# A change to a kernel

A Trainium2 kernel in Tile. Each change is traced through the code before it is run; then its result is given, and at the end why.

## The inputs

From the reference program:

~~~python
D_MODEL = 1024
BATCH = 1
SEQ = 256
DEPTH = 2
N_MIXERS = 2
N_SSM_LAYERS = (DEPTH + 1) // 2
N_ATTN_LAYERS = DEPTH // 2
SSM_WIDTH = D_MODEL
SSM_GROUP = 16
SSM_GROUPS = SSM_WIDTH // SSM_GROUP
SSM_STATE = 64
DT_MIN = 1e-3
DT_MAX = 1e-1
HEAD_DIM = 128
N_HEADS = D_MODEL // HEAD_DIM
ATTN_WIDTH = N_HEADS * HEAD_DIM
ROT_DIM = HEAD_DIM // 4
ROPE_THETA = 500000.0
MOBA_BLOCK = 256
MOBA_TOPK = 3
Q_CHUNK = 128
NORM_EPS = 1e-6
MLA_HEADS = 8
MLA_NOPE = 64
MLA_ROPE = 32
MLA_V = 64
MLA_Q_RANK = 256
MLA_KV_RANK = 128
Q_BLOCK = 128
CONV_CH = 512
CONV_WIDTH = 31
RET_HEADS = 4
RET_DK = 128
RET_DV = 256
RET_CHUNK = 128
FFN_HIDDEN = -(-8 * D_MODEL // (3 * 256)) * 256
N_BRANCH = 3
ROPE_BASE = 10000.0
EPS = 1e-6
IN_SPLITS = (MLA_Q_RANK, MLA_KV_RANK, MLA_ROPE, 2 * CONV_CH,
             RET_HEADS * RET_DK, RET_HEADS * RET_DK, RET_HEADS * RET_DV, RET_HEADS * RET_DV,
             N_BRANCH * D_MODEL)
_drawn_inputs = setup_inputs
def setup_inputs(seed=0):
    out = dict(first_inputs(seed))
    for name, value in second_inputs(seed + 1).items():
        if name != "x":
            out[name + "_2"] = value
    return out
def setup_inputs(seed=0):
    import zlib
    import numpy as np
    out = dict(_drawn_inputs(seed))
    spreads = {}
    factors = {'norm_g': 3.538,
     'ssm_a_re': 43.493,
     'ssm_b_glu': 8.0,
     'attn_q_gain': 8.0,
     'attn_k_gain': 8.0,
     'ln_ffn_post_2': 16.783,
     'mla_q_norm_2': 21.819,
     'mla_kv_norm_2': 8.0,
     'conv_ln_g_2': 22.512,
     'conv_ln_b_2': 23.856,
     'ret_gn_g_2': 27.552,
     'ln_mix_post_2': 8.0,
     'ln_ffn_pre_2': 3.658,
     'conv_b_dw_2': 8.0,
     'ret_decay_logits_2': 29.72}
    for name, (base, spread) in spreads.items():
        noise = np.random.default_rng([zlib.crc32(name.encode()), seed]).standard_normal(out[name].shape)
        drawn = base * np.exp(spread * noise) if base else spread * noise
        out[name] = __import__('jax').numpy.asarray(drawn.astype(out[name].dtype))
    for name, factor in factors.items():
        out[name] = (out[name] * factor).astype(out[name].dtype)
    return out
~~~

## The kernel

This version passes the check below. Parts that the changes do not touch are left out, as marked.

~~~python
from contextlib import ExitStack
from collections import deque
import itertools
import math
import numpy as np
import concourse.bass as bass
import concourse.tile as tile
from concourse import mybir
F32 = mybir.dt.float32
F32R = mybir.dt.float32r
I32 = mybir.dt.int32
AF = mybir.ActivationFunctionType
ALU = mybir.AluOpType
AX = mybir.AxisListType
PSUM = bass.MemoryType.PSUM
DRAM = bass.MemoryType.DRAM
EPS = 1e-6
TAPS = 3
AHEAD = 4
EARLY = 3
ORDER = "k1 z1 q0 k0 v0 z0 q1 v1".split()
RATES = [1, 1, 1, 1, 1, 1, 2, 2]
C = 512
KT = 2
TWO_PI_HI, TWO_PI_MID, TWO_PI_LO = 6.28125, 0.0019350051879882812, 3.019916050561733e-07
MAGIC = 12582912.0
def col_layout():
    off, n = {}, 0
    for name, w in (("norm_g", 16), ("mix_pre", 16), ("ffn_pre", 16), ("mcg", 6),
                    ("dw", 248), ("dwb", 8), ("cln_g", 8), ("cln_b", 8), ("b_glu", 8), ("d", 8)):
        off[name] = n
        n += w
    return off, n
def row_layout():
    off, n = {}, 0
    for name, w in (("q_gain", 128), ("k_gain", 128), ("decay", 16), ("inv_m", 16), ("inv_r", 64)):
        off[name] = n
        n += w
    return off, n
COL, NCOL = col_layout()
ROW, NROW = row_layout()
class Net:
    def __init__(self, ctx, tc, I):
        self.tc, self.nc, self.I = tc, tc.nc, I
        nc = self.nc
        pool = lambda name, bufs, **k: ctx.enter_context(tc.tile_pool(name=name, bufs=bufs, **k))
# ... lines 47 to 55 left out
        self.load_after = self.split_after = self.wi = None
        self.n = 0
    def stage(self, pages, temps, raws=0, halves=0):
        if getattr(self, "ctx0", None):
            self.ctx0.close()
        self.ctx0 = ExitStack()
        self.temps = temps
        self.wn, self.more = {}, {"raw": raws, "hi": halves, "lo": halves}
        self.bp = self.ctx0.enter_context(self.tc.tile_pool(name=self.nm("bp"), bufs=pages))
        self.sp = self.ctx0.enter_context(self.tc.tile_pool(name=self.nm("sp"), bufs=2))
    def xpage(self):
        return [self.xp.tile([128, 1024], F32, tag="x", name=self.nm("x")) for _ in range(2)]
    def nm(self, s):
        self.n += 1
        return f"{s}_{self.n}"
    def page(self, shape, name, dt=F32):
        assert int(np.prod(shape[1:])) <= 1024, shape
        return self.bp.tile(shape, dt, tag="q4", name=self.nm(name))
    def tmp(self, shape, tag, bufs=None, dt=F32):
        n = int(np.prod(shape[1:]))
        assert n <= 512, shape
        if n > 32:
            tag, bufs = "pg", self.temps
        elif n <= 8:
            tag, bufs = "t8", 32
        else:
            tag, bufs = "t32", 16
        return self.sp.tile(shape, dt, tag=tag, name=self.nm(tag), **({"bufs": bufs} if bufs else {}))
    def small(self):
        return self.sm.tile([128, C], F32, tag="sm", name=self.nm("sm"))
    def acc(self):
        return self.mm.tile([128, C], F32, tag="mm", name=self.nm("mm"))
    def pump(self):
        self.drain(self.soon)
        for _ in range(self.rate):
            if self.fill:
                self.fill.popleft()()
        for _ in range(self.rate2):
            if self.fill2:
                (self.fill2.popleft() or (lambda: None))()
    def drain(self, q):
        while q:
            q.popleft()()
# ... lines 99 to 112 left out
    def wbuf(self, tag):
        i = self.wn[tag] = self.wn.get(tag, -1) + 1
        more = self.more.get(tag, 0)
        pool, bufs = (self.wp, 4) if i % (4 + more) < 4 else (self.sp, more)
        return pool.tile([128, KT, C], F32 if tag == "raw" else F32R, tag=tag, name=self.nm(tag), bufs=bufs)
    def wtile(self, src, kn, nn, pre=True):
        if pre and self.pre:
            return self.pre.popleft()
        nc = self.nc
        raw, hi, lo = (self.wbuf(t) for t in ("raw", "hi", "lo"))
        r, h, l = raw[:, :kn, :nn], hi[:, :kn, :nn], lo[:, :kn, :nn]
        with self.tc.issue_after(self.load_after.ins) if self.load_after else ExitStack():
            nc.sync.dma_start(r, src.rearrange("(k p) n -> p k n", p=128))
        after = self.split_after
        if self.wi is not None:
            if self.wi >= EARLY:
                after = None, self.pn_split[1]
            self.wi += 1
            if self.wi == 12:
                self.wi = None
        with self.tc.issue_after(after[0].ins) if after and after[0] else ExitStack():
            nc.scalar.activation(h, r, AF.Copy)
        with self.tc.issue_after(after[1].ins) if after else ExitStack():
            self.last_lo = nc.vector.tensor_tensor(l, r, h.bitcast(F32), op=ALU.subtract)
        return hi, lo
    def mm3(self, out, xh, xl, wh, wl, first, last):
        nc = self.nc
        nc.tensor.matmul(out, xh, wh, start=first, stop=False)
        nc.tensor.matmul(out, xh, wl, start=False, stop=False)
        nc.tensor.matmul(out, xl, wh, start=False, stop=last)
    def gemm(self, xs, W, c0, ncols, evac, pts=None):
        KB = len(xs)
        pts = [self.acc(), self.acc()]
        for k0 in range(0, KB, KT):
# ... lines 147 to 157 left out
    def split(self, dh, dl, src, scale=None):
        nc = self.nc
        if scale is None:
            nc.scalar.activation(dh, src, AF.Copy)
            nc.vector.tensor_tensor(dl, src, dh.bitcast(F32), op=ALU.subtract)
        else:
            a = nc.scalar.activation(dh, src, AF.Copy if isinstance(scale, float) else AF.Identity, scale=scale)
            self.last_split = a, nc.vector.scalar_tensor_tensor(dl, src, scale, dh.bitcast(F32), op0=ALU.mult, op1=ALU.subtract)
    def transposed(self, t, row, pages, nb, gains=None, scale=None):
# ... lines 167 to 181 left out
    def pages(self, nb, name="xT"):
        return [(self.page([128, min(4, nb - b), 256], name + "h", F32R), self.page([128, min(4, nb - b), 256], name + "l", F32R))
                for b in range(0, nb, 4)]
    def blocks(self, pages):
        return [(h[:, b, :], l[:, b, :]) for h, l in pages for b in range(h.shape[1])]
# ... lines 187 to 205 left out
    def out_rows(self, xs, W, x, post, out=None):
        nc = self.nc
        KB = len(xs)
# ... lines 209 to 211 left out
        pts = [[self.acc(), self.acc()] for _ in range(2)]
        late = deque()
        def product(t, n, k0, kn, hi, lo):
            s = slice(t * 128, t * 128 + 128)
            for k in range(kn):
                xh, xl = xs[k0 + k]
                self.mm3(pts[t][n], xh[:, s], xl[:, s], hi[:, k, :], lo[:, k, :], k0 + k == 0, k0 + k == KB - 1)
        tiles = [(k0, n) for k0 in range(0, KB, KT) for n in range(2)]
        for i, (k0, n) in enumerate(tiles):
# ... lines 221 to 253 left out
    def rsqrt1(self, v):
        nc = self.nc
        ts, stt = nc.vector.tensor_scalar, nc.vector.scalar_tensor_tensor
        y, w, u, z, w2, r = (self.tmp([128, 1], "r1") for _ in range(6))
        ts(y.bitcast(I32), v.bitcast(I32), -0.5, 1597463007.0, op0=ALU.mult, op1=ALU.add)
        stt(w, y, v, y, op0=ALU.mult, op1=ALU.mult)
        stt(u, w, -10.0 / 3, w, op0=ALU.add, op1=ALU.mult)
        stt(z, u, 5.0, y, op0=ALU.add, op1=ALU.mult)
        stt(w2, z, v, z, op0=ALU.mult, op1=ALU.mult)
        stt(r, w2, -64.0 / 3, z, op0=ALU.add, op1=ALU.mult)
        return r
    def brow(self, src, n, tag):
        t = self.page([128, n], tag)
        self.nc.scalar.dma_start(t, src.to_broadcast([128, n]) if src.shape[0] == 1 else src)
        return t
    def consts(self):
        nc, I = self.nc, self.I
        first = self.cp.tile([128, 232], F32, name="first")
        nc.scalar.dma_start(first, I["c_first"])
        self.ident, self.g0, self.prm = first[:, :128], first[:, 128:136], first[:, 136:]
        self.col = self.cp.tile([128, NCOL], F32, name="colp")
        nc.scalar.dma_start(self.col, I["c_cols"])
    def consts2(self):
        nc, I = self.nc, self.I
        self.row = self.sp.tile([128, NROW], F32, tag="rowp", name="rowp", bufs=1)
        nc.scalar.dma_start(self.row, I["c_rows"].to_broadcast([128, NROW]))
        self.mask = self.sp.tile([128, 128], F32, tag="mask", name="mask", bufs=1)
        nc.scalar.dma_start(self.mask, I["c_mask"])
        self.rope1 = self.sp.tile([128, 2, 2, 16], F32, tag="rope1", name="rope1", bufs=1)
        nc.scalar.dma_start(self.rope1, I["c_rope1"])
    def colp(self, name, i, w):
        o = COL[name] + i * w
        return self.col[:, o:o + w]
    def rowp(self, name, w):
        o = ROW[name]
        return self.row[:, o:o + w]
    def sincos(self, out_c, out_s, ang, tag, after=None):
        nc = self.nc
        sh = list(ang.shape)
# ... lines 293 to 307 left out
    def tables2(self):
        nc, I = self.nc, self.I
        late = lambda: self.tc.issue_after(self.last_lo.ins)
        pos_i = self.sp.tile([128, 2], I32, tag="pos_i", name="pos_i", bufs=1)
        nc.scalar.dma_start(pos_i, I["positions_2"].rearrange("b (t p) -> p (b t)", p=128))
        pos = self.sp.tile([128, 2], F32, tag="pos", name="pos", bufs=1)
# ... lines 314 to 316 left out
        self.cs = self.sp.tile([128, 2, 2, 80], F32, tag="cs", name="cs", bufs=1)
# ... lines 318 to 338 left out
        self.lg = self.sp.tile([128, 16], F32, tag="lg", name="lg", bufs=1)
# ... lines 340 to 344 left out
        self.dist = self.sp.tile([128, 2, 2, 256], F32, tag="dist", name="dist", bufs=1)
# ... lines 346 to 350 left out
    def raw_tiles(self, W, c0, ncols, KB):
        return [W[k0 * 128:(k0 + KT) * 128, c0 + n0:c0 + n0 + C] for k0 in range(0, KB, KT) for n0 in range(0, ncols, C)]
    def load_raw(self):
        tag = ("raw", "hi", "lo")[self.raw_n % 3]
        self.raw_n += 1
        raw = self.wbuf(tag).bitcast(F32)
        self.nc.sync.dma_start(raw, self.todo.popleft().rearrange("(k p) n -> p k n", p=128))
        self.pre.append(raw)
    def gemm_raw(self, xs, ncols, evac, after=None):
        nc = self.nc
        pts = [self.acc() for _ in range(ncols // 256)]
        tiles = [(k0, n0) for k0 in range(0, len(xs), KT) for n0 in range(0, ncols, C)]
        def tile(k0, n0):
            def go(after=after):
                raw = self.pre.popleft()
                for b in range(4):
                    o = pts[n0 // 256 + b // 2][:, (b % 2) * 256:(b % 2) * 256 + 256]
                    for k in range(KT):
                        with self.tc.issue_after(after.ins) if after else ExitStack():
                            self.last_raw = nc.tensor.matmul(o, raw[:, k, b * 128:b * 128 + 128], xs[k0 + k], start=k0 + k == 0 and b % 2 == 0,
                                                             stop=k0 + k == len(xs) - 1, skip_group_check=True)
                if self.todo:
                    self.load_raw()
                self.pump()
                if (k0, n0) == tiles[-1]:
                    for b in range(ncols // 128):
                        evac(b, pts[b // 2][:, (b % 2) * 256:(b % 2) * 256 + 256])
            return go
        return [tile(*t) for t in tiles]
    def gemm_t(self, xs, W, c0, ncols, evac, order=None):
        KB = len(xs)
        nc = self.nc
        order = order or range(0, KB, KT)
        pts = [self.acc() for _ in range(ncols // 256)]
        for k0 in order:
            for n0 in range(0, ncols, C):
                hi, lo = self.wtile(W[k0 * 128:(k0 + KT) * 128, c0 + n0:c0 + n0 + C], KT, C)
                for b in range(4):
                    o = pts[n0 // 256 + b // 2][:, (b % 2) * 256:(b % 2) * 256 + 256]
                    for k in range(KT):
                        xh, xl = xs[k0 + k]
                        wh, wl = hi[:, k, b * 128:b * 128 + 128], lo[:, k, b * 128:b * 128 + 128]
                        first, last = k0 == order[0] and k == 0, k0 == order[-1] and k == KT - 1
                        nc.tensor.matmul(o, wh, xh, start=first and b % 2 == 0, stop=False, skip_group_check=True)
                        nc.tensor.matmul(o, wh, xl, start=False, stop=False, skip_group_check=True)
                        nc.tensor.matmul(o, wl, xh, start=False, stop=last, skip_group_check=True)
                self.pump()
        for b in range(ncols // 128):
            evac(b, pts[b // 2][:, (b % 2) * 256:(b % 2) * 256 + 256])
    def s5_params(self):
        nc = self.nc
# ... lines 402 to 404 left out
        mk = lambda n, k=1: self.sp.tile([128, k, 32], F32, tag="s5" + n, name="s5" + n, bufs=1)
# ... lines 406 to 426 left out
        pw = self.sp.tile([128, 3, 32, 5], F32, tag="s5pw", name="s5pw", bufs=1)
# ... lines 428 to 430 left out
        def neg(k, n):
            ts(pw[:, 0, :, k:k + n], pw[:, 2, :, k:k + n], -1.0, None, op0=ALU.mult)
        def times(out, a, n, re, im):
            sh = [128, 2, 32, n]
            m = [self.sp.tile(sh, F32, tag="s5m%d" % n, name=self.nm("s5m"), bufs=2) for _ in range(2)]
            tt(m[0], a[:, 1:3], re[:, None].to_broadcast(sh), op=ALU.mult)
            tt(m[1], a[:, 0:2], im[:, None].to_broadcast(sh), op=ALU.mult)
            tt(out, m[0], m[1], op=ALU.add)
        neg(1, 1)
        bc = lambda a, n: a.to_broadcast([128, 32, n])
        ts(nr, pw[:, 1, :, 1], -1.0, None, op0=ALU.add)
        for k, n in ((1, 1), (2, 2)):
            times(pw[:, 1:3, :, k + 1:k + 1 + n], pw[:, :, :, 1:1 + n], n, bc(pw[:, 1, :, k:k + 1], n), bc(pw[:, 2, :, k:k + 1], n))
            neg(k + 1, n)
        ni = pw[:, 2, :, 1]
# ... lines 446 to 452 left out
        pf = self.sp.tile([128, 2, 32, 4], F32, tag="s5pf", name="s5pf", bufs=1)
        times(pf, pw[:, :, :, 0:4], 4, bc(t1[:, 0, :, None], 4), bc(t1[:, 1, :, None], 4))
        ps = [self.sp.tile([128, 32, 4], F32, tag="s5ps", name="s5ps", bufs=2) for _ in range(2)]
        tt(ps[0], pf[:, 0], pf[:, 1], op=ALU.add)
        tt(ps[1], pw[:, 1, :, 1:5], pw[:, 2, :, 1:5], op=ALU.add)
        self.Pf, self.Pc = (pf[:, 0], pf[:, 1], ps[0]), (pw[:, 1, :, 1:5], pw[:, 2, :, 1:5], ps[1])
        self.a8 = self.sp.tile([128, 2, 64], F32, tag="s5a8", name="s5a8", bufs=1)
        self.Q = self.sp.tile([128, 3, 16, 32], F32, tag="s5Q", name="s5Q", bufs=1)
        for o in range(2):
            nc.scalar.activation(self.a8[:, o].rearrange("p (r a) -> p r a", r=2), pw[:, 1 - o:3 - o, :, 4], AF.Copy)
        nc.scalar.activation(self.Q[:, :, 0, :], pw[:, :, :, 4], AF.Copy)
        yield
    def s5_x(self, src, name):
        x = self.page([128, 2, 32, 16], name)
        self.nc.vector.tensor_tensor(x[:, 0], src[:, 1], src[:, 0], op=ALU.subtract)
        self.nc.vector.scalar_tensor_tensor(x[:, 1], src[:, 0], -1.0, src[:, 1], op0=ALU.mult, op1=ALU.subtract)
        return x
    def s5_pows(self):
        v, Q = self.nc.vector, self.Q
        for n in (1, 2, 4, 8):
            sh = [128, 2, n, 32]
            m = [self.sp.tile([128, 512], F32, tag="s5pr", name=self.nm("s5q"), bufs=2)[:, :64 * n].rearrange("p (o k a) -> p o k a", o=2, k=n)
                 for _ in range(2)]
            for i in range(2):
                for o in range(2):
                    v.tensor_tensor(m[i][:, o], Q[:, 1 - i + o, 0:n], Q[:, 1 + i, n - 1:n, :].to_broadcast([128, n, 32]), op=ALU.mult)
            v.tensor_tensor(Q[:, 1:3, n:2 * n], m[0], m[1], op=ALU.add)
            v.tensor_scalar(Q[:, 0, n:2 * n], Q[:, 2, n:2 * n], -1.0, None, op0=ALU.mult)
    def cprod(self, q, P, Z, Zx):
        s = slice(8 * q, 8 * q + 8)
        sh = [128, 8, 4, 16]
        pw = lambda a: a[:, s, :, None].to_broadcast(sh)
        zz = lambda a: a[:, s, None, :].to_broadcast(sh)
        k = [self.sp.tile(sh, F32, tag="cmv", name=self.nm("cm"), bufs=3) for _ in range(3)]
        tt = self.nc.vector.tensor_tensor
        tt(k[0], pw(P[2]), zz(Z[:, 0]), op=ALU.mult)
        tt(k[2], pw(P[1]), zz(Zx[:, 1]), op=ALU.mult)
        tt(k[1], pw(P[0]), zz(Zx[:, 0]), op=ALU.mult)
        return k
    def s5_w(self, q):
        k = self.cprod(q, self.Pf, self.bc[0], self.Bx)
        w = [self.ws[:, q, i] for i in range(2)]
        for i in range(2):
            self.nc.vector.tensor_tensor(w[i].rearrange("p a b -> p (a b)"), k[0].rearrange("p a b c -> p (a b c)"),
                                         k[2 - i].rearrange("p a b c -> p (a b c)"), op=ALU.add)
        return w
    def s5_wt(self, W, q, w, after):
        nc = self.nc
        for i in range(2):
            pt = self.small()
            with self.tc.issue_after(after.ins):
                for j in range(4):
                    nc.tensor.transpose(pt[:, j * 128:(j + 1) * 128], w[i][:, j], self.ident)
            nc.scalar.activation(W[i][q // 2][:, 4 * (q % 2):4 * (q % 2) + 4], pt.rearrange("p (j n) -> p j n", j=4), AF.Copy)
    def s5_c(self, cab, q):
        k = self.cprod(q, self.Pc, self.bc[1], self.Cx)
        s = slice(8 * (q % 2), 8 * (q % 2) + 8)
        for i in range(2):
            self.nc.scalar.activation(cab[i][q // 2][:, s, 0], self.bc[1][:, i, 8 * q:8 * q + 8], AF.Copy)
            self.last_c = self.nc.vector.tensor_tensor(cab[i][q // 2][:, s, 1:5], k[0], k[2 - i], op=ALU.add)
    def s5(self, x_in):
        nc, I = self.nc, self.I
        tt = nc.vector.tensor_tensor
        s5p = self.ctx0.enter_context(self.tc.tile_pool(name="s5p", bufs=1))
        dp = self.ctx0.enter_context(self.tc.tile_pool(name="s5d", bufs=1, space=DRAM))
        ud = dp.tile([1024, 256], F32, name="s5ud")
        kd = dp.tile([1024, 112], F32, name="s5kd")
        yd = dp.tile([1024, 256], F32, name="s5yd")
        x = self.xpage()
        for t in range(2):
            nc.sync.dma_start(x[t], x_in[t * 128:(t + 1) * 128, :])
        warm = self.sp.tile([128, 1], F32, tag="warm", name="warm", bufs=1)
        nc.gpsimd.memset(warm, 0.0)
# ... lines 526 to 528 left out
        self.todo = deque(self.raw_tiles(Win, 0, C, 8) + self.raw_tiles(Win, C, C, 8) + self.raw_tiles(Win, 2 * C, C, 8) + self.raw_tiles(Win, 3 * C, C, 8))
        self.bc = [self.page([128, 2, 32, 16], "s5bc") for _ in range(2)]
        for i in range(12):
            self.load_raw()
            if i in (0, 2):
                nc.sync.dma_start(self.bc[i // 2].rearrange("p r q c -> p (r q c)"), I["c_s5"][:, i // 2 * 1024:(i // 2 + 1) * 1024])
        hT = [self.page([128, 4, 256], "s5x") for _ in range(2)]
        xr = [self.page([128, 1024], "s5xr") for _ in range(2)]
# ... lines 537 to 546 left out
        for b in range(0, 8, 2):
            pt = self.small()
            for i in range(2):
                for t in range(2):
                    nc.tensor.transpose(pt[:, i * 256 + t * 128:i * 256 + t * 128 + 128], xr[t][:, (b + i) * 128:(b + i + 1) * 128], self.ident)
            for i in range(2):
                last = nc.scalar.activation(hT[(b + i) // 4][:, (b + i) % 4], pt[:, i * 256:(i + 1) * 256], AF.Identity, scale=g0[:, b + i:b + i + 1])
            if b == 0:
                with self.tc.issue_after(last.ins):
                    sincos()
        next(params)
        xs = [h[:, b] for h in hT for b in range(4)]
        zs = [self.xp.tile([128, 4, 256], F32, tag="x", name=self.nm("s5z")) for _ in range(2)]
        def ev_u(b, p):
            d = self.tmp([128, 4, 64], "s5u")
            nc.scalar.activation(d, p.rearrange("p (j t) -> p t j", t=4), AF.Copy)
            nc.sync.dma_start(ud[b * 128:(b + 1) * 128, :], d.rearrange("p t j -> p (t j)"))
        def ev_z(b, p):
            nc.scalar.activation(zs[b // 4][:, b % 4], p, AF.Copy)
        Bd = [self.page([128, 32, 32], "s5Bd") for _ in range(2)]
        zp = self.sp.tile([128, 48], F32, tag="s5zt", name="s5zt", bufs=1)
# ... lines 568 to 571 left out
        U = s5p.tile([128, 16, 2, 64], F32, name="s5U")
        uv = ud.rearrange("(q n c) (t j) -> q t c n j", q=2, c=16, t=4)
        nc.scalar.dma_start(kv[:, :, 0:48], zp[:, None, :].to_broadcast([128, 8, 48]))
        self.Bx = self.s5_x(self.bc[0], "s5Bx")
        self.ws = s5p.tile([128, 4 * 17 * 64], F32, tag="s5X", name="s5w")[:, :4096].rearrange("p (q i a b) -> p q i a b", q=4, i=2, a=4)
        ws = [self.s5_w(q) for q in range(4)]
        self.Cx = self.s5_x(self.bc[1], "s5Cx")
        cab = [[self.sp.tile([128, 16, 5, 16], F32, tag="s5cab", name=self.nm("s5cab"), bufs=4) for _ in range(2)] for _ in range(2)]
        for q in range(4):
            self.s5_c(cab, q)
        m16 = self.sp.tile([128, 16], F32, tag="s5m16", name="s5m16", bufs=1)
        dk = self.sp.tile([128, 8, 16], F32, tag="s5dk", name="s5dk", bufs=1)
        with self.tc.issue_after(self.last_c.ins):
            nc.vector.tensor_reduce(m16, self.ident.rearrange("p (b c) -> p c b", c=16), axis=AX.X, op=ALU.add)
            tt(dk, m16[:, None, :].to_broadcast([128, 8, 16]), self.colp("d", 0, 8)[:, :, None].to_broadcast([128, 8, 16]), op=ALU.mult)
            self.s5_pows()
        for q in range(4):
            for i in range(2):
                wv = ws[q][i].rearrange("p a (b n) -> p (a b) n", b=2)
                for g in range(2):
                    s = slice(g * 64, g * 64 + 64)
                    nc.scalar.activation(Bd[i][s, 8 * q:8 * q + 8, g * 16:g * 16 + 16], wv[s, :, 0:16], AF.Copy, scale=1.0 if i == 0 else -1.0)
        self.rate = 1
        for h in range(2):
            for go in self.gemm_raw(xs, 512, lambda b, p, h=h: ev_u(4 * h + b, p)):
                go()
            for t in range(4):
                r = h * 64 + (3 - t) * 16
                self.load_after = (nc.sync, nc.scalar)[t % 2].dma_start(U[r:r + 16].rearrange("p a g j -> p (a g) j"), uv[h, t])
        Wl = [[self.page([128, 8, 128], "s5W") for _ in range(2)] for _ in range(2)]
        for q in range(4):
            self.s5_wt(Wl, q, ws[q], self.last_raw)
        def taps():
            pt = self.small()
            for pg in range(8):
                for i in range(2):
                    for q4 in range(4):
                        pr = 2 * (4 * (pg % 4) + q4) + pg // 4
                        nc.tensor.matmul(pt[q4 * 32:q4 * 32 + 32, pg * 64:pg * 64 + 64], Bd[i][:, pr, :],
                                         cab[i][pr // 16][:, pr % 16, 0:4].rearrange("p l c -> p (l c)"),
                                         start=i == 0, stop=i == 1, skip_group_check=True, tile_position=(0, q4 * 32))
            K = self.tmp([128, 8, 64], "s5K")
            nc.scalar.activation(K, pt.rearrange("p (a n) -> p a n", a=8), AF.Copy)
            tt(K[:, :, 0:16], K[:, :, 0:16], dk, op=ALU.add)
            nc.scalar.dma_start(kv[:, :, 48:112], K)
            M = [self.page([128, 8, 2, 64], "s5M") for _ in range(2)]
            km = kd.rearrange("(q m c) n -> q c m n", q=2, c=16)
            for q in range(2):
                for t in range(4):
                    r = q * 64 + (3 - t) * 16
                    for h in range(2):
                        (nc.sync, nc.scalar)[h].dma_start(M[h][r:r + 16].rearrange("p a g n -> p (a g) n"), km[q][:, 16 * h:16 * h + 16, 48 - 16 * t:112 - 16 * t])
            return M
        X = s5p.tile([128, 4 * 17 * 64], F32, tag="s5X", name="s5X").rearrange("p (g s r a) -> p g s r a", g=4, s=17, r=2)
        nc.gpsimd.memset(X[:, 0, 0], 0.0)
        for q in range(2):
            r = slice(q * 64, q * 64 + 64)
            for h in range(2):
                for i in range(2):
                    pt = self.small()
                    for qq in range(8):
                        for g in range(2):
                            lx = nc.tensor.matmul(pt[g * 64:g * 64 + 64, qq * 64:qq * 64 + 64],
                                                  Wl[i][h][r, qq, g * 64:g * 64 + 64], U[r, 8 * h + qq, g, :],
                                                  start=True, stop=True, skip_group_check=True)
                    xo = X[:, :, 1:, i, 16 * h:16 * h + 16].rearrange("p g k (a q) -> p q a g k", q=2)[:, q]
                    nc.scalar.activation(xo, pt.rearrange("p (a g k) -> p a g k", a=8, g=4), AF.Copy, scale=1.0 if i == 0 else -1.0)
            if q == 0:
                M = taps()
        for k in range(1, 16):
            pr = self.sp.tile([128, 2, 4, 64], F32, tag="s5pr", name=self.nm("s5pr"), bufs=2)
            sh = [128, 4, 64]
            xp, xn = (X[:, :, s].rearrange("p g r a -> p g (r a)") for s in (k, k + 1))
            for o in range(2):
                tt(pr[:, o], self.a8[:, o, None, :].to_broadcast(sh), xp, op=ALU.mult)
            pv = pr.rearrange("p o g (r a) -> p r (o g) a", r=2)
            tt(pv[:, 0], pv[:, 0], pv[:, 1], op=ALU.add)
            xo = X[:, :, k + 1].rearrange("p g r a -> p r g a")
            tt(xo, pr[:, :, :, 0:32], xo, op=ALU.add)
        for g in range(1, 4):
            if g == 1:
# ... lines 653 to 655 left out
                for i in range(2):
                    tt(pr[o][:, i], self.Q[:, 1 - o + i], X[:, g, 0, i, None, :].to_broadcast([128, 16, 32]), op=ALU.mult)
            for o in range(2):
                tt(pr[o][:, 0], pr[o][:, 0], pr[o][:, 1], op=ALU.add)
                if g < 3:
                    tt(X[:, g + 1, 0, o], pr[o][:, 0, 15], X[:, g, 16, o], op=ALU.add)
            for o in range(2):
                xo = X[:, g, 1:16, o]
                ls = tt(xo, pr[o][:, 0, :15], xo, op=ALU.add)
                self.split_after = last, ls
        Y = [self.page([128, 8, 2, 64], "s5Y") for _ in range(2)]
        def inside(h):
            pts = [self.small(), self.small()]
            for d in range(2):
                for qq in range(8):
                    for q in range(2):
                        g = (q + d) % 2
                        r = slice(q * 64, q * 64 + 64)
                        nc.tensor.matmul(pts[g][r, qq * 64:qq * 64 + 64], M[h][r, qq, g, :], U[r, 8 * h + qq, g, :],
                                         start=True, stop=True, skip_group_check=True)
            for g in range(2):
                nc.scalar.activation(Y[h][:, :, g, :], pts[g].rearrange("p (q j) -> p q j", j=64), AF.Copy)
        self.fill2 += [None] * 2 + [lambda h=h: inside(h) for h in range(2)]
        zg = deque()
        for h in range(2):
            zg += self.gemm_raw(xs, 512, lambda b, p, h=h: ev_z(4 * h + b, p))
        for i in range(7):
            zg.popleft()(lx)
        self.drain(self.fill2)
        gT = self.pages(8, "s5g")
        gf = [self.page([128, 4, 4, 64], "s5gf") for _ in range(2)]
        yw = yd.rearrange("(b p) n -> p b n", p=128)
        yv = yd.rearrange("(q n c) (t j) -> q t c n j", q=2, c=16, t=4)
        for h in range(2):
            pts = [self.small(), self.small()]
            for q, qq, i, g in itertools.product(range(2), range(8), range(2), range(2)):
                pr = 2 * (8 * h + qq) + q
                r = slice(g * 64, g * 64 + 64)
                lc = nc.tensor.matmul(pts[g][q * 64:q * 64 + 64, qq * 64:qq * 64 + 64].rearrange("p (g k) -> p g k", g=4),
                                      cab[i][pr // 16][r, pr % 16, 1:5].rearrange("p l c -> p (l c)"), X[r, :, 0:16, i, pr],
                                      start=i == 0, stop=i == 1, skip_group_check=True)
            if zg:
                zg.popleft()(lc)
            if h == 0:
                order = (0, 4, 2, 6)
                Wg = I["ssm_w_glu"][0]
                for k0, n0 in list(itertools.product(order, (0, C)))[:4]:
                    self.pre.append(self.wtile(Wg[k0 * 128:(k0 + KT) * 128, n0:n0 + C], KT, C, False))
            for g in range(2):
                nc.vector.tensor_tensor(Y[h][:, :, g, :], pts[g].rearrange("p (q j) -> p q j", j=64), Y[h][:, :, g, :], op=ALU.add)
            for q in range(2):
                for t in range(4):
                    r = q * 64 + t * 16
                    nc.sync.dma_start(yv[q, t][:, 16 * h:16 * h + 16], Y[h][r:r + 16].rearrange("p a g j -> p (a g) j"))
            for b in (2 * h, 2 * h + 4):
                y = self.tmp([128, 2, 4, 64], "s5y")
                nc.sync.dma_start(y.rearrange("p b t j -> p b (t j)"), yw[:, b:b + 2])
                i = b % 4
                g = gf[b // 4][:, i:i + 2]
# ... lines 715 to 718 left out
                nat = lambda a: a[:, i:i + 2, :].rearrange("p b (j t) -> p b t j", t=4)
                lg = nc.scalar.activation(nat(gh), g, AF.Copy)
                ll = nc.vector.tensor_tensor(nat(gl), g, nat(gh).bitcast(F32), op=ALU.subtract)
        self.split_after = lg0, ll0
        mT = self.pages(8, "s5m")
        hb = self.sp.tile([128, 8], F32, tag="s5hb", name="s5hb", bufs=1)
        with self.tc.issue_after(last.ins):
            nc.vector.tensor_scalar(hb, self.colp("b_glu", 0, 8), 0.5, None, op0=ALU.mult)
        def ev_glu(b, p):
            th = self.tmp([128, 256], "s5th")
            nc.scalar.activation(th, p, AF.Tanh, bias=hb[:, b:b + 1], scale=0.5)
            m = self.tmp([128, 256], "s5mm")
            nc.vector.tensor_tensor(m.rearrange("p (j t) -> p t j", t=4), gf[b // 4][:, b % 4],
                                    zs[b // 4][:, b % 4].rearrange("p (j t) -> p t j", t=4), op=ALU.mult)
            nc.vector.scalar_tensor_tensor(m, zt[b // 4][:, b % 4], 1.0, m, op0=ALU.add, op1=ALU.mult)
            nc.vector.scalar_tensor_tensor(m, th, 1.0, m, op0=ALU.add, op1=ALU.mult)
            mh, ml = (a[:, b % 4, :] for a in mT[b // 4])
            self.split(mh, ml, m, 0.25)
        zt = [self.page([128, 4, 256], "s5zt") for _ in range(2)]
        def tanh(h):
            with self.tc.issue_after(lg.ins):
                nc.scalar.activation(zt[h], zs[h], AF.Tanh, scale=0.5)
        self.fill2 += [lambda h=h: tanh(h) for h in range(2)]
        self.gemm_t(self.blocks(gT), I["ssm_w_glu"][0], 0, 1024, ev_glu, order)
        self.load_after = self.split_after = None
        return self.out_rows(self.blocks(mT), I["ssm_w_out"][0], x, None)
    def mix(self, l, x):
        nc, I = self.nc, self.I
# ... lines 747 to 749 left out
        W = I["w_in_2"][l]
# ... lines 751 to 759 left out
        def ev_gate(n):
            def ev(t, p):
                gate[t, n] = self.tmp([128, C], "gate", 6)
                nc.scalar.activation(gate[t, n], p, AF.Tanh, scale=hf(t))
            return ev
        def ev_y(i, n):
            def ev(t, p):
                d = mg[t][:, n * C:(n + 1) * C]
                if i == 0:
                    nc.vector.scalar_tensor_tensor(d, gate[t, n], 1.0, p, op0=ALU.add, op1=ALU.mult)
                else:
                    y = self.tmp([128, C], "mg_y")
                    nc.vector.scalar_tensor_tensor(y, gate[t, n], 1.0, p, op0=ALU.add, op1=ALU.mult)
                    nc.vector.tensor_tensor(d, d, y, op=ALU.add)
                if i == 1:
                    self.soon.append(lambda: self.transposed(t, d, mT[n:n + 1], 4, None, 0.5))
            return ev
        for i in (0, 2, 1):
            for n in range(2):
                self.gemm(xs, W, 4512 + i * 1024 + n * C, C, ev_gate(n))
            self.drain(self.fill2 if i == 2 else self.fill if i == 1 else None)
            for n in range(2):
                self.gemm(self.blocks(branches[i][1]), branches[i][0], n * C, C, ev_y(i, n))
        return self.out_rows(self.blocks(mT), I["w_out_2"][l], x, I["ln_mix_post_2"][l:l + 1, :])
    def conv(self, l, xs, W, hf):
        nc = self.nc
        aT = self.sp.tile([128, 4, 286], F32, tag="aT", name=self.nm("aT"), bufs=1)
# ... lines 787 to 789 left out
        def ev_a(t, p):
            ar[t] = self.tmp([128, C], "cv_a")
            nc.scalar.activation(ar[t], p, AF.Identity, scale=hf(t))
        def ev_g(t, p):
            th = self.tmp([128, C], "cv_t")
            nc.scalar.activation(th, p, AF.Tanh, scale=hf(t))
            nc.vector.scalar_tensor_tensor(th, th, 1.0, ar[t], op0=ALU.add, op1=ALU.mult)
            def turn():
                pt = self.small()
                for b in range(4):
                    nc.tensor.transpose(pt[:, b * 128:(b + 1) * 128], th[:, b * 128:(b + 1) * 128], self.ident)
                nc.scalar.activation(aT[:, :, 15 + t * 128:143 + t * 128], pt.rearrange("p (b n) -> p b n", b=4), AF.Copy)
            turn()
        self.gemm(xs, W, 416, C, ev_a)
# ... lines 804 to 810 left out
        def tap(b, w0, w1):
            for w in range(w0, w1):
                src = aT[:, b, w:w + 256]
                sc = dw[:, b * 31 + w:b * 31 + w + 1]
                if w == 0:
                    nc.vector.tensor_scalar(cacc[:, b, :], src, sc, dwb[:, b:b + 1], op0=ALU.mult, op1=ALU.add)
                else:
                    nc.vector.scalar_tensor_tensor(cacc[:, b, :], src, sc, cacc[:, b, :], op0=ALU.mult, op1=ALU.add)
        def norm(t):
            pt = self.small()
            for b in range(4):
                nc.tensor.transpose(pt[:, b * 128:(b + 1) * 128], cacc[:, b, t * 128:t * 128 + 128], self.ident)
# ... lines 823 to 832 left out
        def silu(b2):
            hg, hb = self.tmp([128, 4], "cv_hg"), self.tmp([128, 4], "cv_hb")
            nc.vector.tensor_scalar(hg, lng, 0.5, None, op0=ALU.mult)
            nc.vector.tensor_scalar(hb, lnb, 0.5, None, op0=ALU.mult)
            pt = self.small()
            for b in range(2):
                for t in range(2):
# ... lines 840 to 871 left out
    def mla_in(self, l, xs, W, rstd):
        nc = self.nc
        cT = self.pages(3, "mcT")
        kpe = self.sp.tile([128, 2, 32], F32, tag="kpe", name=self.nm("kpe"), bufs=1)
# ... lines 876 to 897 left out
    def mla(self, l, parts):
        nc, I = self.nc, self.I
# ... lines 900 to 903 left out
        def ev_q(c0, nn):
            def ev(t, p):
                nc.scalar.activation(qr[t][:, c0:c0 + nn], p, AF.Identity, scale=qrs[:, t:t + 1])
            return ev
        def ev_kv(g):
            def ev(t, p):
                pv = p.rearrange("p (h d) -> p h d", h=4)
                k = krs[:, t:t + 1]
                nc.scalar.activation(kr[t][:, 4 * g:4 * g + 4, :64], pv[:, :, :64], AF.Identity, scale=k)
                nc.scalar.activation(vr[:, t, 4 * g:4 * g + 4, :], pv[:, :, 64:], AF.Identity, scale=k)
            return ev
# ... lines 915 to 921 left out
        scale = 96.0 ** -0.5
        rsum = self.sp.tile([128, 2, 8], F32, tag="m_sum", name=self.nm("m_sum"), bufs=1)
        po, o, pTs = {}, {}, {}
        def rows(t):
            q4 = qr[t].rearrange("p (h d) -> p h d", h=8)
            co = self.cs[:, 0, t, None, :16].to_broadcast([128, 8, 16])
            si = self.cs[:, 1, t, None, :16].to_broadcast([128, 8, 16])
            self.rope_rows(q4[:, :, 64:80], q4[:, :, 80:96], q4[:, :, 64:80], q4[:, :, 80:96], co, si, "mr")
            nc.scalar.activation(kr[t][:, :, 64:], kpe[:, t, None, :].to_broadcast([128, 8, 32]), AF.Copy)
        def turn(t, g):
            q4 = qr[t].rearrange("p (h d) -> p h d", h=8)
            for src, dst in ((kr[t], kT), (q4, qT)):
                pt = self.small()
                for h in range(4):
                    nc.tensor.transpose(pt[:96, h * 128:(h + 1) * 128], src[:, 4 * g + h, :], self.ident)
                nc.scalar.activation(dst[g][:, :, t * 128:t * 128 + 128],
                                     pt[:96].rearrange("p (h n) -> p h n", h=4), AF.Copy)
        def score(h):
            ps = self.small()
            for t in range(2):
                nc.tensor.matmul(ps[:, t * 256:(t + 1) * 256], qT[h // 4][:, h % 4, t * 128:t * 128 + 128], kT[h // 4][:, h % 4, :], start=True, stop=True)
            mx = self.tmp([128, 2], "m_mx")
            nc.vector.tensor_reduce(mx, ps.rearrange("p (t k) -> p t k", t=2), axis=AX.X, op=ALU.max)
            nc.vector.tensor_scalar(mx, mx, -scale, None, op0=ALU.mult)
            pr = self.tmp([128, 2, 256], "m_p")
            for t in range(2):
                nc.scalar.activation(pr[:, t, :], ps[:, t * 256:(t + 1) * 256], AF.Exp, bias=mx[:, t:t + 1], scale=scale,
                                     accum_out=rsum[:, t, h:h + 1])
            pTs[h] = pr
# ... lines 951 to 992 left out
    def retention(self, l, xs, W, rstd, half, gn):
        nc, I = self.nc, self.I
# ... lines 995 to 998 left out
        def ev_qk(dst, f):
            def ev(t, p):
                cr = self.sp.tile([128, 2, 64], F32, tag="rcr", name=self.nm("rcr"), bufs=2)
# ... lines 1002 to 1006 left out
                def turn():
                    pt = self.small()
                    for h in range(4):
                        nc.tensor.transpose(pt[:, h * 128:(h + 1) * 128], r[:, h, :], self.ident)
                    nc.scalar.activation(dst[:, :, t * 128:t * 128 + 128], pt.rearrange("p (h n) -> p h n", h=4), AF.Copy)
# ... lines 1012 to 1015 left out
        def ev_v(n):
            def ev(t, p):
                nc.scalar.activation(vr[t][:, n * C:(n + 1) * C], p, AF.Identity, scale=rstd[:, t:t + 1])
            return ev
        def ev_g(n):
            def ev(t, p):
                s = slice(n * C, (n + 1) * C)
                th = self.tmp([128, C], "r_th")
                nc.scalar.activation(th, p, AF.Tanh, scale=half[:, t:t + 1])
                nc.vector.scalar_tensor_tensor(gs[t][:, s], th, 1.0, p, op0=ALU.add, op1=ALU.mult)
                nc.vector.tensor_tensor(gs[t][:, s], gs[t][:, s], gn[:, s], op=ALU.mult)
            return ev
        P, pos, on, mv = {}, {}, {}, {}
        retT = self.pages(8)
        def score(h):
            o = l * 8 + h
            p = self.tmp([128, 2, 256], "r_P")
            nc.vector.tensor_scalar(p, self.dist[:, 0], self.lg[:, o:o + 1], None, op0=ALU.mult)
            nc.vector.scalar_tensor_tensor(p, self.dist[:, 1], self.lg[:, o + 4:o + 5], p, op0=ALU.mult, op1=ALU.add)
            nc.scalar.activation(p, p, AF.Exp)
            ps = self.small()
            for m in range(2):
                nc.tensor.matmul(ps[:, m * 256:(m + 1) * 256], kT[:, h, m * 128:m * 128 + 128], qT[:, h, :], start=True, stop=True)
            nc.vector.tensor_tensor(p, ps.rearrange("p (m n) -> p m n", m=2), p, op=ALU.mult)
            P[h] = p
# ... lines 1041 to 1081 left out
    def moba(self, x):
        nc, I = self.nc, self.I
        hT, rstd, half = self.prenorm(x, self.colp("norm_g", 1, 8))
        xs = self.blocks(hT)
        W = I["attn_w_in"][0]
        T = {name: [self.page([128, 4, 256], "a" + name + "T") for _ in range(2)] for name in ("q", "k")}
# ... lines 1088 to 1103 left out
                def turn():
                    pt = self.small()
                    for h in range(4):
                        nc.tensor.transpose(pt[:, h * 128:(h + 1) * 128], r[:, h], self.ident)
                    nc.scalar.activation(T[name][n][:, :, t * 128:t * 128 + 128],
                                         pt.rearrange("p (h n) -> p h n", h=4), AF.Copy)
# ... lines 1110 to 1114 left out
        on = [self.page([128, 1024], "a_o") for _ in range(2)]
        def ev_v(n):
            def ev(t, p):
                nc.scalar.activation(vr[t][:, n * C:(n + 1) * C], p, AF.Identity, scale=rstd[:, t:t + 1])
            return ev
        def ev_z(n):
            def ev(t, p):
                s = slice(n * C, (n + 1) * C)
                th = self.tmp([128, C], "r_th")
                nc.scalar.activation(th, p, AF.Tanh, scale=half[:, t:t + 1])
                nc.vector.scalar_tensor_tensor(zs[t][:, s], th, 1.0, p, op0=ALU.add, op1=ALU.mult)
            return ev
        scale = 128.0 ** -0.5
        rsum = self.sp.tile([128, 2, 8], F32, tag="m_sum", name=self.nm("a_sum"), bufs=1)
# ... lines 1129 to 1144 left out
        def turn(h):
            pt = self.small()
            for i in range(3):
                nc.tensor.transpose(pt[:, i * 128:(i + 1) * 128], pr[h][:, i], self.ident)
            pT[h] = self.tmp([128, 3, 128], "a_pT")
            nc.scalar.activation(pT[h], pt[:, :384].rearrange("p (k t) -> p k t", k=3), AF.Copy)
# ... lines 1151 to 1167 left out
        def out(n, t):
            s = slice(n * C, (n + 1) * C)
            nc.vector.tensor_tensor(on[t][:, s], on[t][:, s], zs[t][:, s], op=ALU.mult)
            self.transposed(t, on[t][:, s], oT[n:n + 1], 4)
        f = self.fill2
        oT = self.pages(8)
        def scores(n):
            h = 4 * n
            return [lambda: score(h), lambda: score(h + 1), lambda: (score(h + 2), turn(h)), lambda: (score(h + 3), turn(h + 1)),
                    lambda: turn(h + 2), lambda: turn(h + 3)]
        def after(n, fn):
            return [lambda t=t: fn(n, t) for t in range(2)]
        col = lambda i, n: i * 1024 + n * C
        wait = [(("q0", "k0"), scores(0)), (("q1", "k1"), scores(1)), (("q0", "k0", "v0"), after(0, value)), (("q0", "k0", "v0", "z0"), after(0, out)),
                (("q1", "k1", "v1"), after(1, value)), (("q1", "k1", "v1", "z1"), after(1, out))]
        done = set()
        for i, g in enumerate(ORDER):
# ... lines 1185 to 1190 left out
            done.add(g)
            for w in list(wait):
                if done.issuperset(w[0]):
                    f += w[1]
# ... lines 1195 to 1198 left out
        nc, I = self.nc, self.I
# ... lines 1200 to 1207 left out
            def ev_g(t, p, sg=sg, nn=nn):
                sg[t] = self.tmp([128, C], "ff_g", 3)
                nc.scalar.activation(sg[t][:, :nn], p, AF.Silu, scale=rstd[:, t:t + 1])
            def ev_u(t, p, sg=sg, nn=nn, nb=nb, fp=fp):
                f = self.tmp([128, C], "ff_f", 2)
                nc.vector.scalar_tensor_tensor(f[:, :nn], p, rstd[:, t:t + 1], sg[t][:, :nn], op0=ALU.mult, op1=ALU.mult)
                self.soon.append(lambda: self.transposed(t, f, fp, nb))
# ... lines 1215 to 1218 left out
def _cols(a, w):
    a = np.asarray(a).reshape(-1, w, 128)
    return a.transpose(2, 0, 1).reshape(128, -1)
# ... lines 1222 to 1248 left out
_WEIGHTS = ["norm_g", "ssm_w_in", "ssm_w_glu", "ssm_w_out", "attn_w_in", "attn_w_out", "positions_2", "ln_mix_post_2", "ln_ffn_post_2",
            "ret_gn_g_2", "w_in_2", "mla_w_uq_2", "mla_w_ukv_2", "mla_w_o_2", "conv_w_pw_2", "ret_w_o_2", "w_out_2",
            "ffn_w_gate_2", "ffn_w_up_2", "ffn_w_down_2"]
def network(ctx, tc, I, x_in, out):
    net = Net(ctx, tc, I)
    net.stage(15, 4)
    net.consts()
    x = net.s5(x_in[0])
    net.stage(20, 10, 0, 2)
    net.consts2()
    x = net.moba(x)
    for l in range(2):
        x = net.mix(l, x)
        x = net.ffn(l, x, out[0] if l else None)
    net.ctx0.close()
def kernel(**inputs):
# ... lines 1265 to 1268 left out
    arrays, I = {}, {}
    for name, a in host.items():
        a = np.ascontiguousarray(a)
        arrays["in_" + name] = a
        I[name] = nc.dram_tensor("in_" + name, a.shape, mybir.dt.from_np(a.dtype), kind="ExternalInput").ap()
    out = nc.dram_tensor("out_0", (1, 256, 1024), F32, kind="ExternalOutput").ap()
# ... lines 1275 to 1279 left out
~~~

## The check

Each version is built for the chip and then run in the instruction-level simulator with its race detector on. The run must end, and the outputs must be finite and agree with the reference within bounds. A version can fail by a data race, a semaphore race, a deadlock, NaN or inf, wrong values, a read of memory that it has not written, or a refusal by the build. The simulator fills memory that was never written with NaN and refuses most reads of bytes that still belong to an earlier tile. Tile gives a tile its slot at its first write; tiles of one tag take their slots in the order in which the code first writes them, while other ready work may be reordered; a deadlock over slots is found when the kernel is built. The race detector takes semaphore waits and drains, with what follows from them, as order. Queue order serves between TensorE's matmuls and transposes, except in the row-tile case below; on another engine it does not order a compute instruction's write after an earlier compute instruction's read, whatever the distance. It also counts as data races, when nothing orders them, two engines on one PSUM bank and 32-partition quadrant, reads included; two matmuls from different row tiles of one tiling mode into one bank and quadrant; and two Pool instructions in which different Q7 cores both read or both write the same 16 partitions, the cores being counted from each operand's start partition. A wait on an engine's compute instruction covers its earlier compute instructions. Most reads of SBUF or PSUM bytes last written under another tensor's name are refused, padding included.

## Change 1, to the kernel above

~~~diff
--- before.py
+++ after.py
@@ -504,11 +504,12 @@
                 for j in range(4):
                     nc.tensor.transpose(pt[:, j * 128:(j + 1) * 128], w[i][:, j], self.ident)
             nc.scalar.activation(W[i][q // 2][:, 4 * (q % 2):4 * (q % 2) + 4], pt.rearrange("p (j n) -> p j n", j=4), AF.Copy)
-    def s5_c(self, cab, q):
+    def s5_c(self, cab, q, after):
         k = self.cprod(q, self.Pc, self.bc[1], self.Cx)
         s = slice(8 * (q % 2), 8 * (q % 2) + 8)
         for i in range(2):
-            self.nc.scalar.activation(cab[i][q // 2][:, s, 0], self.bc[1][:, i, 8 * q:8 * q + 8], AF.Copy)
+            with self.tc.issue_after(after.ins):
+                self.nc.scalar.activation(cab[i][q // 2][:, s, 0], self.bc[1][:, i, 8 * q:8 * q + 8], AF.Copy)
             self.last_c = self.nc.vector.tensor_tensor(cab[i][q // 2][:, s, 1:5], k[0], k[2 - i], op=ALU.add)
     def s5(self, x_in):
         nc, I = self.nc, self.I
@@ -578,7 +579,7 @@
         self.Cx = self.s5_x(self.bc[1], "s5Cx")
         cab = [[self.sp.tile([128, 16, 5, 16], F32, tag="s5cab", name=self.nm("s5cab"), bufs=4) for _ in range(2)] for _ in range(2)]
         for q in range(4):
-            self.s5_c(cab, q)
+            self.s5_c(cab, q, last)
         m16 = self.sp.tile([128, 16], F32, tag="s5m16", name="s5m16", bufs=1)
         dk = self.sp.tile([128, 8, 16], F32, tag="s5dk", name="s5dk", bufs=1)
         with self.tc.issue_after(self.last_c.ins):
@@ -597,7 +598,7 @@
                 go()
             for t in range(4):
                 r = h * 64 + (3 - t) * 16
-                self.load_after = (nc.sync, nc.scalar)[t % 2].dma_start(U[r:r + 16].rearrange("p a g j -> p (a g) j"), uv[h, t])
+                self.load_after = nc.sync.dma_start(U[r:r + 16].rearrange("p a g j -> p (a g) j"), uv[h, t])
         Wl = [[self.page([128, 8, 128], "s5W") for _ in range(2)] for _ in range(2)]
         for q in range(4):
             self.s5_wt(Wl, q, ws[q], self.last_raw)
@@ -620,7 +621,7 @@
                 for t in range(4):
                     r = q * 64 + (3 - t) * 16
                     for h in range(2):
-                        (nc.sync, nc.scalar)[h].dma_start(M[h][r:r + 16].rearrange("p a g n -> p (a g) n"), km[q][:, 16 * h:16 * h + 16, 48 - 16 * t:112 - 16 * t])
+                        nc.sync.dma_start(M[h][r:r + 16].rearrange("p a g n -> p (a g) n"), km[q][:, 16 * h:16 * h + 16, 48 - 16 * t:112 - 16 * t])
             return M
         X = s5p.tile([128, 4 * 17 * 64], F32, tag="s5X", name="s5X").rearrange("p (g s r a) -> p g s r a", g=4, s=17, r=2)
         nc.gpsimd.memset(X[:, 0, 0], 0.0)
@@ -635,7 +636,7 @@
                                                   Wl[i][h][r, qq, g * 64:g * 64 + 64], U[r, 8 * h + qq, g, :],
                                                   start=True, stop=True, skip_group_check=True)
                     xo = X[:, :, 1:, i, 16 * h:16 * h + 16].rearrange("p g k (a q) -> p q a g k", q=2)[:, q]
-                    nc.scalar.activation(xo, pt.rearrange("p (a g k) -> p a g k", a=8, g=4), AF.Copy, scale=1.0 if i == 0 else -1.0)
+                    lxa = nc.scalar.activation(xo, pt.rearrange("p (a g k) -> p a g k", a=8, g=4), AF.Copy, scale=1.0 if i == 0 else -1.0)
             if q == 0:
                 M = taps()
         for k in range(1, 16):
@@ -662,19 +663,20 @@
             for o in range(2):
                 xo = X[:, g, 1:16, o]
                 ls = tt(xo, pr[o][:, 0, :15], xo, op=ALU.add)
-                self.split_after = last, ls
+                self.split_after = lxa, ls
         Y = [self.page([128, 8, 2, 64], "s5Y") for _ in range(2)]
+        yp = {}
         def inside(h):
-            pts = [self.small(), self.small()]
+            yp[h] = [self.small(), self.small()]
             for d in range(2):
                 for qq in range(8):
                     for q in range(2):
                         g = (q + d) % 2
                         r = slice(q * 64, q * 64 + 64)
-                        nc.tensor.matmul(pts[g][r, qq * 64:qq * 64 + 64], M[h][r, qq, g, :], U[r, 8 * h + qq, g, :],
-                                         start=True, stop=True, skip_group_check=True)
+                        nc.tensor.matmul(yp[h][g][r, qq * 64:qq * 64 + 64], M[h][r, qq, g, :], U[r, 8 * h + qq, g, :],
+                                         start=qq == 0, stop=False, skip_group_check=True)
             for g in range(2):
-                nc.scalar.activation(Y[h][:, :, g, :], pts[g].rearrange("p (q j) -> p q j", j=64), AF.Copy)
+                nc.scalar.activation(self.tmp([128, 8], "s5see"), yp[h][g].rearrange("p (q j) -> p q j", j=64)[:, :, 63], AF.Copy)
         self.fill2 += [None] * 2 + [lambda h=h: inside(h) for h in range(2)]
         zg = deque()
         for h in range(2):
@@ -687,22 +689,22 @@
         yw = yd.rearrange("(b p) n -> p b n", p=128)
         yv = yd.rearrange("(q n c) (t j) -> q t c n j", q=2, c=16, t=4)
         for h in range(2):
-            pts = [self.small(), self.small()]
+            pts = yp[h]
             for q, qq, i, g in itertools.product(range(2), range(8), range(2), range(2)):
                 pr = 2 * (8 * h + qq) + q
                 r = slice(g * 64, g * 64 + 64)
                 lc = nc.tensor.matmul(pts[g][q * 64:q * 64 + 64, qq * 64:qq * 64 + 64].rearrange("p (g k) -> p g k", g=4),
                                       cab[i][pr // 16][r, pr % 16, 1:5].rearrange("p l c -> p (l c)"), X[r, :, 0:16, i, pr],
-                                      start=i == 0, stop=i == 1, skip_group_check=True)
+                                      start=False, stop=i == 1, skip_group_check=True)
             if zg:
                 zg.popleft()(lc)
             if h == 0:
                 order = (0, 4, 2, 6)
                 Wg = I["ssm_w_glu"][0]
-                for k0, n0 in list(itertools.product(order, (0, C)))[:4]:
+                for k0, n0 in list(itertools.product(order, (0, C)))[:3]:
                     self.pre.append(self.wtile(Wg[k0 * 128:(k0 + KT) * 128, n0:n0 + C], KT, C, False))
             for g in range(2):
-                nc.vector.tensor_tensor(Y[h][:, :, g, :], pts[g].rearrange("p (q j) -> p q j", j=64), Y[h][:, :, g, :], op=ALU.add)
+                nc.scalar.activation(Y[h][:, :, g, :], pts[g].rearrange("p (q j) -> p q j", j=64), AF.Copy)
             for q in range(2):
                 for t in range(4):
                     r = q * 64 + t * 16
~~~

### Trace

**Step 1. The diff, hunk by hunk.**
- `s5_c` takes `after`. The two ACT copies per q into `cab[..][:, s, 0]` are traced inside `issue_after(after.ins)`.
- The call passes `last`, the final ACT write of `hT`.
- The U loads all go on `nc.sync`. `load_after` is therefore a sync DMA; it was a scalar one (t=3).
- The M loads all go on `nc.sync`.
- `lxa` names the ACT evacuation into X.
- `split_after` becomes `lxa, ls`. `inside(h)` puts its two `sm` tiles in `yp[h]`, uses `start=qq == 0, stop=False`, and no longer writes Y. An ACT reads column 63 of each 64-column block into a `t8` tile.
- The output loop takes `pts = yp[h]` and uses `start=False`.
- Three glu weight tiles are preloaded, not four. Y is written by one ACT copy, where a DVE add stood.

**Step 2. `s5_c` after `last`.** Does the name exist, and can the edge close a cycle? `last = nc.scalar.activation(hT...` runs for b=0,2,4,6, and the call comes later. The last value is b=6, i=1. Both ends are ACT instructions, and the edge runs from a later traced instruction to an earlier one. `hT` needs xr and the identity, never `cab`. The four `s5cab` tiles have `bufs=4`, so none waits for a slot. The DVE write covers `[:, s, 1:5]` and ACT covers `[:, s, 0]`; together all five l entries are filled before `taps` reads 0:4. No cycle forms.

**Step 3. U and M loads on sync.** U rows are r = h*64+(3-t)*16: 48, 32, 16, 0, then 112, 96, 80, 64, all 128 partitions. Each reads `ud`, written by `ev_u`'s DMAs on the same queue. The Trainium skill (DMA: Bandwidth & Descriptors) says one queue does not order two DMAs and that a completion wait is needed; `ud` is a Tile DRAM tile, so its read-after-write dependency produces that wait. M reads `kd`, whose writers are the two scalar DMAs through `kv`, and gets its wait the same way. Could the sync queue block on something behind itself? The `kd` write needs K, `taps`, Bd and cab, all traced before the M loads. Their raw loads also come earlier. The destinations and shapes are unchanged.

**Step 4. `load_after`.** In `wtile` the sync load now takes an edge to the U load with h=1, t=3. That load needs only the first two `gemm_raw` products. The `wtile` calls are traced much later, so the edge points backwards. `load_raw` does not use it.

**Step 5. `split_after = lxa, ls`.** `lxa` is bound eight times; the last is q=1, h=1, i=1, before the g loop. It is an ACT instruction, matching the `after[0].ins` use around the ACT split. `ls` is DVE, as before. This only orders.

**Step 6. Start bits in `inside`.** Trace h=0 over d, qq, q.
- d=0, qq=0: q=0 writes `yp[0][0][0:64, 0:64]` with start; q=1 writes `yp[0][1][64:128, 0:64]` with start.
- d=0, qq=1..7: no start. Columns 64..511 have clear bits, so they are overwritten and their bits set.
- d=1, qq=0: q=0 writes `yp[0][1][0:64]` with start; q=1 writes `yp[0][0][64:128]` with start.

Does the d=1 start erase the bits that d=0 set in the other half? The Trainium skill (PSUM) gives the zero region as the bank times the written 32-partition quadrants. A start on partitions 0:64 touches quadrants 0 and 1; quadrants 2 and 3 stay set. The `taps` matmuls depend on the same rule: at each pg, four q4 starts precede the four i=1 accumulations in one bank. After d=1, qq=7, every bit of both banks is set.

**Step 7. Accumulation in the output loop.** First trip q=0, qq=0, i=0, g=0: `pts[0][0:64, 0:64]`, `start=False`, adds onto the inside product. i=1 adds again. Middle trip q=1, qq=3, g=0: `pts[0][64:128, 192:256]`. Last trip q=1, qq=7, i=1, g=1: `pts[1][64:128, 448:512]`. The inside term has q in the partitions, qq in the block, g in the tile and 64 columns j; the loop has the same, with j split as 4×16. The old code added exactly these two through `Y[h][:, :, g, :]`. The sum is the same up to rounding.

**Step 8. Row tiles.** For g=0, q=1, `inside` reads rows 64:128 and writes `yp[h][0][64:128]`; the loop reads rows g*64 = 0:64 and writes the same quadrants. These are different row tiles in one bank and quadrant, so queue order is not enough. What orders them? The ACT read `yp[h][g]...[:, :, 63]` takes columns 63, 127, ..., 511 on all 128 partitions, overlapping every inside matmul of that bank, so ACT waits for the last one. Each loop matmul covers its block's column 63, so its write follows the ACT read. The first loop matmul into a bank waits for that ACT instruction, and PE order carries the rest. The chain is PE, ACT, PE, by semaphore. Within `inside` alone quadrants 0,1 always come from row tile 0 and 2,3 from row tile 1; within the loop, bank g always comes from row tile g. This closes for both h.

**Step 9. The `t8` tile and the mid-group read.** `self.tmp([128, 8], ...)` has n=8, hence tag `t8` with 32 buffers. Output and input are both [128, 8]. ACT may read PSUM, and the PSUM page allows a synchronised mid-group read. All the elements read were written. Nothing reads the tile, so it frees after its write. The other `t8` tiles of this stage are in left-out lines; the tag is at most about 1 KiB of data.

**Step 10. PSUM slots.** Four `sm` tiles are now held together: two by `inside(0)`, two by `inside(1)`. `yp[0]` frees only after its loop, which is traced after `inside(1)`. Are there four? The `bufs` of `sm` is in left-out `__init__`. `gemm_t` with 1024 columns holds four `mm` banks, so at most four remain of eight. The printed lines do not set fewer than four. Between `inside` and the loops, the visible z products use `acc()` and `ev_z` uses no `small()`. The second z product's evacuation at h=0 likewise needs no `sm`. With four slots nothing waits.

**Step 11. Page slots.** Y[1] is now first written after gf and gT pages. Live then: at most hT 2, Y 2, gf 2, gT 4, ten of 15, since M and Wl have their last readers traced earlier. In `gemm_t`: gT 4, gf 2, mT 4, zt 2, twelve. No page wait depends on later work.

**Step 12. Preload of three.** The raw tiles number 16; the u products use 8. `zg` has 8: seven go before the loops, the eighth at h=0 before the appends, leaving `pre` empty. The three tiles are (0,0), (0,C), (4,0). `gemm_t` pops these in the same order, then traces (4,C) itself with an empty `pre`. The tag counters advance in the same order.

**Step 13. Y.** ACT reads `pts` after all loop matmuls in the bank, writes both g halves of Y[h], and the DMAs to `yd` follow. No DVE read of Y remains. In h=1 PE writes `yp[1]`, different banks from ACT's `yp[0]` reads.

**Step 14. Weighing.** No certain fault was found. The riskiest new access is the loop's `start=False` matmul into a bank filled from another row tile; the column-63 ACT read orders it, and the quadrant-wise start keeps its bits. The remaining doubt is the hidden size of `sm`. The forecast is that the version passes.

Verdict before the run: it passes the check (chance of passing: 88 in 100).

### Result

The version passed the check. It also gave the right result on a Trainium2 chip.

## Why change 1 passed

A near version failed with a data race:

~~~text
PsumBankConflict: PSUM bank conflict (core 0): PE WRITE(sm_147_919) and the earlier PE WRITE(sm_147_919) both use PSUM bank 6, partitions 0-31, and nothing orders them: the earlier instruction is PE instruction #391 and engine PE is only synchronized with PE instructions through #304. PSUM collision: two Tensor Engine matmuls from different row tiles (stationary operands at SBUF partitions 0 and 64, tiling mode 64x64) write the same PSUM bank quadrant (partitions 0-63 and 0-63) without ordering. The PE array runs different row tiles of one tiling mode concurrently; on trn2 this is NRT error 1004 (PSUM_COLLISION) at 4 or more fp32 columns per matmul and silently wrong sums at 1-2 columns.
[cut]
~~~

From that version to this one:

~~~diff
--- before.py
+++ after.py
@@ -675,5 +675,7 @@
                         r = slice(q * 64, q * 64 + 64)
                         nc.tensor.matmul(yp[h][g][r, qq * 64:qq * 64 + 64], M[h][r, qq, g, :], U[r, 8 * h + qq, g, :],
-                                         start=True, stop=False, skip_group_check=True)
+                                         start=qq == 0, stop=False, skip_group_check=True)
+            for g in range(2):
+                nc.scalar.activation(self.tmp([128, 8], "s5see"), yp[h][g].rearrange("p (q j) -> p q j", j=64)[:, :, 63], AF.Copy)
         self.fill2 += [None] * 2 + [lambda h=h: inside(h) for h in range(2)]
         zg = deque()
~~~

The place easiest to break is the join in `yp[h]`. The products of `inside` and the later `start=False` products now share one bank. For g=1, q=0, `inside` reads rows 0:64 and the loop reads rows 64:128, while both write partitions 0:64. The message states the deciding rule: different row tiles of one tiling mode on one bank quadrant need ordering, and TensorE's queue does not give it.

The near version had no read between the two groups. Its message, a PE write against a PE write on `sm_147_919` with operands at partitions 0 and 64, shows that race; with both writes on partitions 0-63, only the g=1, q=0 pair fits it. Here the ACT copy of `[:, :, 63]` reads a column of every 64-column block. It therefore waits for the bank's `inside` matmuls, and the loop's matmuls wait for it. Within each group, one row tile serves each quadrant of a bank.

`start=qq == 0` keeps the values right. By the Trainium skill's PSUM page, a start clears the bits of the whole bank in the quadrants written. `start=True` at every qq would leave only the qq=7 block's bits set, and the loop would overwrite the other seven `inside` products. That second fault was not run separately; the near version stopped at the race. The d=1 start touches the bank's other two quadrants.

The trace in hindsight. Step 8 decided it: it found the change of row tile in one quadrant and closed it with the column-63 read, which is what the near version lacks. Step 6 closed the start bits. Steps 9 and 10 rested on left-out lines: the other `t8` users in this stage and the `bufs` of `sm`. The result settles the open doubt of step 10: four `sm` tiles held together did not deadlock, since the version was built and ran. The chip run also gave the right result.

To carry over. When two matmul groups from different row tiles of one tiling mode are merged into one PSUM bank and quadrant, look for a wait or a drain that orders them, such as comes from a read by another engine between them that overlaps the writes of both, and check that no start clears the bits of a product that is still to be added to.
